# Start-up of the input projection: order of the norm statistics and second-half transposed copies on ScalarE and VectorE, and order of the hi/lo matmul passes on TensorE

A Trainium2 kernel in raw Bass, reviewed for correctness before it was run.

## The reference

~~~python
import jax, jax.numpy as jnp
from jax import lax
import numpy as np
D_MODEL = 1024
BATCH = 1
SEQ = 1024
DEPTH = 1
POOL_WIDTH = D_MODEL // 2
POOL_WINDOWS = (2, 4, 8, 16)
POOL_GROUP = POOL_WIDTH // len(POOL_WINDOWS)
LRU_WIDTH = D_MODEL - POOL_WIDTH
LRU_HEADS = 8
LRU_HEAD_DIM = LRU_WIDTH // LRU_HEADS
CONV_WIDTH = 4
LRU_C = 8.0
MIX_WIDTH = POOL_WIDTH + LRU_WIDTH
IN_WIDTH = POOL_WIDTH + 2 * LRU_WIDTH
D_FF = ((8 * D_MODEL // 3 + 255) // 256) * 256
EPS = 1e-6
kernel_name = "hymba_pool_rglru_block"
def rmsnorm(x, g):
    xf = x.astype(jnp.float32)
    y = xf * lax.rsqrt(jnp.mean(xf * xf, axis=-1, keepdims=True) + EPS)
    return (y * g.astype(jnp.float32)).astype(x.dtype)
def pool_mixer(u, pool_w, pool_scale):
    B, S, _ = u.shape
    uf = u.astype(jnp.float32)
    pos = jnp.arange(1, S + 1, dtype=jnp.float32)[None, :, None]
    outs = []
    for g, w in enumerate(POOL_WINDOWS):
        ug = uf[..., g * POOL_GROUP:(g + 1) * POOL_GROUP]
        cs = jnp.cumsum(ug, axis=1)
        lag = jnp.pad(cs[:, :S - w], ((0, 0), (w, 0), (0, 0)))
        mean = (cs - lag) / jnp.minimum(pos, float(w))
        outs.append(mean - ug)
    d = jnp.stack(outs, axis=2)
    y = jnp.einsum('bsgc,gcd->bsgd', d, pool_w.astype(jnp.float32)).reshape(B, S, POOL_WIDTH)
    return (y * pool_scale.astype(jnp.float32)).astype(u.dtype)
def causal_depthwise_conv(u, w, b):
    C = u.shape[-1]
    y = lax.conv_general_dilated(
        u, w[:, None, :].astype(u.dtype), window_strides=(1,),
        padding=[(CONV_WIDTH - 1, 0)], dimension_numbers=('NWC', 'WIO', 'NWC'),
        feature_group_count=C)
    return y + b.astype(u.dtype)
def _lin_combine(c1, c2):
    a1, b1 = c1
    a2, b2 = c2
    return a1 * a2, a2 * b1 + b2
def rg_lru(xc, w_a, b_a, w_i, b_i, lam):
    B, S, C = xc.shape
    xf = xc.astype(jnp.float32)
    xh = xf.reshape(B, S, LRU_HEADS, LRU_HEAD_DIM)
    r = jax.nn.sigmoid(jnp.einsum('bshc,hcd->bshd', xh, w_a.astype(jnp.float32)).reshape(B, S, C) + b_a.astype(jnp.float32))
    i = jax.nn.sigmoid(jnp.einsum('bshc,hcd->bshd', xh, w_i.astype(jnp.float32)).reshape(B, S, C) + b_i.astype(jnp.float32))
    log_a = -LRU_C * r * jax.nn.softplus(-lam.astype(jnp.float32))
    a = jnp.exp(log_a)
    mult = jnp.sqrt(jnp.maximum(-jnp.expm1(2.0 * log_a), 0.0))
    bterm = mult * (i * xf)
    _, h = lax.associative_scan(_lin_combine, (a, bterm), axis=1)
    return h.astype(xc.dtype)
def setup_inputs(seed: int = 0) -> dict:
    key = jax.random.key(seed)
    ks = jax.random.split(key, 24)
    f32 = jnp.float32
    def nrm(k, shape, fan_in):
        return jax.random.normal(k, shape, f32) * (fan_in ** -0.5)
    def gain(k, shape):
        return 1.0 + 0.05 * jax.random.normal(k, shape, f32)
    x = jax.random.normal(ks[0], (BATCH, SEQ, D_MODEL), f32)
    ln1_g = gain(ks[1], (DEPTH, D_MODEL))
    w_in = nrm(ks[2], (DEPTH, D_MODEL, IN_WIDTH), D_MODEL)
    pool_w = nrm(ks[3], (DEPTH, len(POOL_WINDOWS), POOL_GROUP, POOL_GROUP), POOL_GROUP)
    pool_scale = 1.0 + 0.1 * jax.random.normal(ks[4], (DEPTH, POOL_WIDTH), f32)
    conv_w = nrm(ks[5], (DEPTH, CONV_WIDTH, LRU_WIDTH), CONV_WIDTH)
    conv_b = 0.02 * jax.random.normal(ks[6], (DEPTH, LRU_WIDTH), f32)
    w_a = nrm(ks[7], (DEPTH, LRU_HEADS, LRU_HEAD_DIM, LRU_HEAD_DIM), LRU_HEAD_DIM)
    b_a = 0.02 * jax.random.normal(ks[8], (DEPTH, LRU_WIDTH), f32)
    w_i = nrm(ks[9], (DEPTH, LRU_HEADS, LRU_HEAD_DIM, LRU_HEAD_DIM), LRU_HEAD_DIM)
    b_i = 0.02 * jax.random.normal(ks[10], (DEPTH, LRU_WIDTH), f32)
    u = jax.random.uniform(ks[11], (DEPTH, LRU_WIDTH), f32, minval=0.9, maxval=0.999)
    s = u ** (1.0 / LRU_C)
    lam = jnp.log(s) - jnp.log1p(-s)
    gn_pool_g = gain(ks[12], (DEPTH, POOL_WIDTH))
    gn_lru_g = gain(ks[13], (DEPTH, LRU_WIDTH))
    w_out = nrm(ks[14], (DEPTH, MIX_WIDTH, D_MODEL), MIX_WIDTH)
    ln2_g = gain(ks[15], (DEPTH, D_MODEL))
    w_ffn_gate = nrm(ks[16], (DEPTH, D_MODEL, D_FF), D_MODEL)
    w_ffn_up = nrm(ks[17], (DEPTH, D_MODEL, D_FF), D_MODEL)
    w_ffn_down = nrm(ks[18], (DEPTH, D_FF, D_MODEL), D_FF)
    lnf_g = gain(ks[19], (D_MODEL,))
    return {"x": x, "ln1_g": ln1_g, "w_in": w_in, "pool_w": pool_w, "pool_scale": pool_scale,
            "conv_w": conv_w, "conv_b": conv_b, "w_a": w_a, "b_a": b_a, "w_i": w_i, "b_i": b_i,
            "lam": lam, "gn_pool_g": gn_pool_g, "gn_lru_g": gn_lru_g, "w_out": w_out,
            "ln2_g": ln2_g, "w_ffn_gate": w_ffn_gate, "w_ffn_up": w_ffn_up,
            "w_ffn_down": w_ffn_down, "lnf_g": lnf_g}
def reference(x, ln1_g, w_in, pool_w, pool_scale, conv_w, conv_b, w_a, b_a, w_i, b_i,
              lam, gn_pool_g, gn_lru_g, w_out, ln2_g, w_ffn_gate, w_ffn_up, w_ffn_down, lnf_g):
    h = x
    for l in range(DEPTH):
        n = rmsnorm(h, ln1_g[l])
        proj = n @ w_in[l]
        u_pool = proj[..., :POOL_WIDTH]
        u_lru = proj[..., POOL_WIDTH:POOL_WIDTH + LRU_WIDTH]
        u_gate = proj[..., POOL_WIDTH + LRU_WIDTH:]
        y_pool = pool_mixer(u_pool, pool_w[l], pool_scale[l])
        xc = causal_depthwise_conv(u_lru, conv_w[l], conv_b[l])
        y_lru = rg_lru(xc, w_a[l], b_a[l], w_i[l], b_i[l], lam[l]) * jax.nn.gelu(u_gate)
        mix = jnp.concatenate([rmsnorm(y_pool, gn_pool_g[l]), rmsnorm(y_lru, gn_lru_g[l])], axis=-1)
        h = h + mix @ w_out[l]
        n2 = rmsnorm(h, ln2_g[l])
        h = h + (jax.nn.silu(n2 @ w_ffn_gate[l]) * (n2 @ w_ffn_up[l])) @ w_ffn_down[l]
    return rmsnorm(h, lnf_g)
_drawn_inputs = setup_inputs
def setup_inputs(seed=0):
    import zlib
    import numpy as np
    out = dict(_drawn_inputs(seed))
    spreads = {}
    factors = {'b_a': 21.86, 'b_i': 8.0}
    for name, (base, spread) in spreads.items():
        noise = np.random.default_rng([zlib.crc32(name.encode()), seed]).standard_normal(out[name].shape)
        drawn = base * np.exp(spread * noise) if base else spread * noise
        out[name] = __import__('jax').numpy.asarray(drawn.astype(out[name].dtype))
    for name, factor in factors.items():
        out[name] = (out[name] * factor).astype(out[name].dtype)
    return out
~~~

## The kernel before

This version passed the check below.

Parts that the change does not touch are left out, as marked.

~~~python
from contextlib import ExitStack
import concourse.bass as bass
from concourse import mybir
F32 = mybir.dt.float32
F32R = mybir.dt.float32r
ALU = mybir.AluOpType
AX = mybir.AxisListType
ACT = mybir.ActivationFunctionType
P = 128
KIB = 1024
def hymba_pool_rglru_block(nc, x, ln1_g, w_in, pool_w, pool_scale, conv_w, conv_b, w_a, b_a, w_i, b_i,
                           lam, gn_pool_g, gn_lru_g, w_out, ln2_g, w_gate, w_up, w_down, lnf_g, out):
    S, D = x.shape[1], x.shape[2]
    HALF = S // 2
    TT = S // P
    KT = D // P
    GW = pool_w.shape[1] * pool_w.shape[2]
    GT = GW // P
    TAPS = conv_w.shape[1]
    HD = w_a.shape[2]
    F = w_gate.shape[2]
    FT = F // P
    NP = FT // 2
    KH = KT // 2
    PAD = 16
    WINDOWS = (2, 4, 8, 16)
    EPS = 1e-6
    LRU_C = 8.0
    COLS = list(range(GT, 2 * GT)) + list(range(GT)) + list(range(2 * GT, 3 * GT))
    NC_IN = len(COLS)
# ... lines 31 to 37 left out
    hid_ops = nc.dram_tensor("hid_ops", [NP, 7, P, HALF], F32, kind="Internal")
    with ExitStack() as ctx:
        BASE = (nc.sbuf_base + 255) // 256 * 256
        ctx.enter_context(nc.sbuf_tensor("arena", [P, 207 * 256], F32))
# ... lines 42 to 84 left out
        T_AT = {"T2": (T_hi23, 0, 1, 1), "T3": (T_hi23, 1, 0, 1), "T1": (T_hi14, 0, 0, 0), "T4": (T_hi14, 1, 1, 0)}
        gu_raw = [at(f"gu_raw{s}", 96 + 8 * s, [P, 2, KT, P]) for s in range(2)]
        RING = 4
        RING_AT = (184.25, 188.25, 192.25, 112)
# ... lines 89 to 111 left out
        FREE_END = [104, 106, 108, 110, 112, 114, 184.25, 186.25, 188.25]
        EARLY, STEPS = 4, 5
        RING_H = (FREE_RAW0 + FREE_END[0:1], FREE_B11[0:4] + FREE_END[1:2], FREE_B11[4:8] + FREE_END[2:3],
# ... lines 115 to 120 left out
        DN_AT = FREE_B21 + FREE_T3 + FREE_T1 + FREE_T4 + FREE_B22 + FREE_END[5:]
        DN_ORDER = [("11", k) for k in range(NP)] + [(b, k) for k in range(NP) for b in ("22", "12")] \
# ... lines 123 to 153 left out
        psum = [ctx.enter_context(nc.psum_tensor(f"bank{b}", [P, 512], F32)) for b in range(8)]
        pj, pg, pt = psum[0:4], psum[4:6], psum[6:8]
        def sem(name):
            return ctx.enter_context(nc.semaphore(name))
# ... lines 158 to 255 left out
        NROWS = row
# ... lines 257 to 262 left out
        def cols(c):
            return slice(c * P, (c + 1) * P)
        def half(i):
            return slice(i * HALF, (i + 1) * HALF)
        def padded(i):
# ... lines 268 to 271 left out
        OUT = [(q, m) for q in range(2) for m in range(TT)] + [(q, m) for m in range(TT) for q in (2, 3)]
        WO_ORDER = (0, 1, 3, 2)
# ... lines 274 to 281 left out
        PRODUCTS = ("M1", "M6", "M2", "M7", "M5", "M4", "M3")
        A_OF = {"M1": "A11", "M6": "S2", "M2": "A12", "M7": "S3", "M5": "S1", "M4": "A22", "M3": "S4"}
        CHAIN = {"M1": 0, "M2": 0, "M6": 1, "M7": 1, "M4": 1, "M5": 2, "M3": 2}
        OPENS = ("M1", "M6", "M5")
        M7_BANK = 7
        SECOND = ("M1", "M2", "M6", "M7", "M5", "M4", "M3")
# ... lines 288 to 291 left out
        NE = 4 + 7 * (FT - 1)
        def gu_count(f):
            return 32 * (f // 2 + 1) - 16 * (f % 2)
        ENTRIES = [(0, a) for a in ("A11", "A12", "A21", "A22")] \
            + [(f, A_OF[pr]) for f in range(1, FT) for pr in products(f)]
        T_HI = [(t, g) for t in ("T2", "T3", "T1", "T4") for g in range(2)]
# ... lines 298 to 305 left out
        WSUMS = ("S1", "S3", "S2", "S4")
# ... lines 307 to 320 left out
        NSTEP = 7 * NP
        DSUM_AT = {}
# ... lines 323 to 325 left out
        DSUMS = [nk for s in sorted(DSUM_AT) for nk in DSUM_AT[s]]
        DIRECT = NP - 1
# ... lines 328 to 331 left out
        DSUM_OF = {"M6": "T2", "M7": "T3", "M5": "T1", "M4": "T4"}
        def dsum_count(name, k):
            return DSUMS.index((name, k)) + 1
        D_BLOCK = {"M1": "11", "M6": "11", "M2": "21", "M7": "12", "M5": "12", "M4": "11", "M3": "22"}
        H_STORE = ("A11", "S2", "A12", "S3", "S1", "A22", "S4")
        D_QUAD = {"M6": (0, 1), "M2": (0, 0), "M7": (1, 1), "M5": (1, 1), "M4": (1, 0), "M3": (0, 1)}
        TAIL_K = range(NP - 4, NP)
        ADD_AT = {NP * (PRODUCTS.index(pr) + 1) + STEPS - 1 + m: (pr, m)
                  for pr in ("M6", "M2", "M7", "M5", "M4") for m in range(4)}
        KEEP_QUADS = ((0, 1), (1, 1), (1, 0))
        KEEP_AT = {NP + STEPS - 1: 1, NP + STEPS: 1, NP + STEPS + 1: 1, NP + STEPS + 2: 2, NP + STEPS + 3: 2,
                   NP + STEPS + 4: 2, NP + STEPS + 5: 2, NP + STEPS + 6: 1}
        FIN_ORDER = [4, 5, 6, 7, 0, 1, 2, 3]
        def quad(m, th, dh):
            return h[:, 4 * th + m, 512 * dh:512 * dh + 512]
        BATCHES = ((4, 6), (6, TT), (0, 4))
        NB = len(BATCHES)
        X_ORDER = ((6, 7, 4, 5, 0, 1, 2, 3), tuple(range(KT)))
        def xt_bank(i, k):
            return psum[4 + k if k < 4 else ((2, 3, 0, 1), (5, 6, 7, 5))[i][k - 4]]
        def x_count(i, k):
            return KT * i + X_ORDER[i].index(k) + 1
        def gate_bank(n):
# ... lines 355 to 359 left out
        UNITS = [(0, 0), (1, 0), (2, 0), (0, 1), (1, 1), (2, 1)] + [(c, i) for c in range(3, NC_IN) for i in range(2)]
# ... lines 361 to 364 left out
        def w_before(c):
            return {3: 1, 4: 0}[c] if c in (3, 4) else c - 2
        def w_count(c):
            return c + 2
        def w_loads(c):
            return len([j for j in range(c + 1) if j % 2 == c % 2 and j != 2])
        U_BY_ACT = [(c, i) for c in range(NC_IN) for i in range(2) if i == 1 or not POOL0 <= c < GATE0]
# ... lines 372 to 375 left out
        NCONST = 3 + 4 + PAD
        block = ctx.enter_context(nc.Block())
        @block.sync
        def _(sp_q):
            def load_w_in(c):
                if c >= 3:
                    sp_q.wait_ge(w_hi_ok, w_count(w_before(c)))
                    sp_q.wait_ge(w_lo_ok, w_count(w_before(c)))
                sp_q.dma_start(w_tiles(c)[0], w_in_v[:, :, cols(COLS[c])])\
                    .then_inc(w2_in if c == 2 else w_in_slot[c % 2], 16)
# ... lines 386 to 429 left out
            for j, q in enumerate(WO_ORDER):
                if j == 0:
                    sp_q.wait_ge(w_hi_ok, w_count(NC_IN - 1))
                    sp_q.wait_ge(w_lo_ok, w_count(NC_IN - 1))
                else:
                    sp_q.wait_ge(wo_hi_ok, j)
# ... lines 436 to 522 left out
        def _(pool):
            steps = 0
            def step(ins):
                nonlocal steps
                steps += 1
                ins.then_inc(zeroed, 1)
                pool.wait_ge(zeroed, steps)
            step(pool.memset(ident[:], 0.0))
# ... lines 531 to 551 left out
            def nT_lo_a(m):
                pool.wait_ge(raw_ok, 2 * m + 1)
                pool.wait_ge(n_hi_ok, 2 * (TT + m) + 1)
                pool.tensor_tensor(nT_lo[:, 0:KH, cols(m)], raw[0][:, :, cols(m)], f32(nT_hi[:, 0:KH, cols(m)]),
                                   ALU.subtract).then_inc(nlo_a_ok, 1)
            def split_entry(n):
# ... lines 558 to 579 left out
        def _(act):
            def split_w(c):
                raw_, hi_, _ = w_tiles(c)
                if c == 2:
                    act.wait_ge(w2_in, 16)
                elif c == 1:
                    act.wait_ge(w_in_slot[1], 16)
                else:
                    act.wait_ge(w_in_slot[c % 2], 16 * w_loads(c))
                    act.wait_ge(proj_ok, after(w_before(c)))
                act.copy(hi_, raw_).then_inc(w_hi_ok, 1)
            def split_first(b):
                act.wait_ge(w0_right_in if b else w_in_slot[0], 16)
                k = slice(KH * b, KH * (b + 1))
                act.copy(w_hi[0][:, k], w_raw[:, 0, k]).then_inc(w_hi_ok, 1)
            def x_hi(i, k):
                act.wait_ge(xT_ok, x_count(i, k))
                act.activation(nT_hi[:, k, half(i)], xt_bank(i, k)[:], ACT.Copy, scale=g_col[:, k:k + 1])\
                    .then_inc(n_hi_ok, 1)
            def nT_hi_part(n):
                for b in range(2):
                    act.wait_ge(xT_ok, 2 * n + b + 1)
                    bank = pt_of(n)[b]
                    if n >= TT:
                        act.copy(raw[b][:, :, cols(n % TT)], bank[:].rearrange("p (k n) -> p k n", k=4))\
                            .then_inc(raw_ok, 1)
                    act.copy(nT_hi[:, 4 * b:4 * b + 4, cols(n % TT)],
                             bank[:].rearrange("p (k n) -> p k n", k=4)).then_inc(n_hi_ok, 1)
            def squares(n, t, scratch):
                if sq_pos(n) > 0:
                    act.wait_ge(sq_ok, sq_pos(n))
                src_ = h[:, t, :] if n < TT or n >= 2 * TT else h[:, t, :].rearrange("p (a b) -> p a b", a=KH)
                act.activation(scratch, src_, ACT.Square, accum_out=ssq[:, n:n + 1]).then_inc(sq_ok, 1)
            def norm_sqrt(n, lo, hi):
                act.wait_ge(var_ok, n)
                act.activation(sd[:, lo:hi], var[:, lo:hi], ACT.Sqrt).then_inc(sd_ok, 1)
            def x_squares(t):
                act.wait_ge(x_in[t], 16)
                squares(t, t, sumA[:, PAD:])
            act.dma_start(g_rows[:], ln1_g.rearrange("o (k p) -> (o k) p", p=P)).then_inc(g_rows_in, 16)
            act.wait_ge(consts, 2)
            act.activation(early[:], ones[:], ACT.Sqrt)
            act.wait_ge(gT_ok, 1)
            act.copy(g_col[:], psum[2][:, 0:KT]).then_inc(g_col_ok, 1)
            act.wait_ge(g_col_ok, 1)
            split_first(1)
            for k in X_ORDER[0][0:4]:
                x_hi(0, k)
            split_first(0)
            for k in X_ORDER[0][4:8]:
                x_hi(0, k)
            split_w(1)
            act.wait_ge(consts, NCONST)
            x_squares(4)
            x_squares(5)
            norm_sqrt(1, *BATCHES[0])
            split_w(2)
            x_squares(6)
            x_squares(7)
            norm_sqrt(2, *BATCHES[1])
            for t in range(4):
                x_squares(t)
            norm_sqrt(3, *BATCHES[2])
            act.wait_ge(vT_ok, 1)
            act.copy(vec[:, 0:NROWS], psum[3][:, 0:NROWS]).then_inc(vec_ok, 1)
            for k in range(KT):
                x_hi(1, k)
            act.wait_ge(bcast_ok, 1)
            act.copy(rb[:], pg[0][:]).then_inc(rb_ok, 1)
            act.wait_ge(abs_ok, 1)
            act.activation(sp[:, 1], sp[:, 0], ACT.Exp, scale=-1.0).then_inc(exp_ok, 1)
            def evacuate(c, i):
                u = position(c, i)
                act.wait_ge(proj_ok, u + 1)
                if i == 0 and c >= 2:
                    if c < POOL0 + 2:
                        act.wait_ge(xc_ok, c - 1)
                    elif c < GATE0 + 2:
                        act.wait_ge(d_ok, c - 1 - POOL0)
                    else:
                        act.wait_ge(lmul_ok, c - 1 - GATE0)
                if i == 0:
                    act.wait_ge(u_first_ok, c + 1)
                if c < POOL0:
                    if i == 0 and c == 0:
                        act.wait_ge(vec_ok, 1)
                    if i == 0 and c >= 2:
                        act.wait_ge(gates_ok, 4 * (c - 1))
                        act.wait_ge(ix_ok, 2 * c - 3)
                    if i == 0:
                        src_ = ub[c % 2][:, padded(0)]
                    else:
                        src_ = pj[u % 4][:]
                        act.copy(ub[c % 2][:, padded(i)], src_)
                    act.activation(xc[c % 2][:, half(i)], src_, ACT.Identity,
                                   bias=v("conv_b", c), scale=v("conv_w", (TAPS - 1) * GT + c)).then_inc(u_ok, 1)
                elif c < GATE0:
                    if i == 1:
                        act.copy(ub[c % 2][:, padded(i)], pj[u % 4][:]).then_inc(u_ok, 1)
                else:
                    src_ = ub[c % 2][:, padded(0)] if i == 0 else pj[u % 4][:]
                    act.activation(ub[c % 2][:, padded(i)], src_, ACT.Gelu_apprx_tanh).then_inc(u_ok, 1)
            def sigmoids(j, i):
                for g, (dst, bias) in enumerate(((rg[:], "b_a"), (ig_ring[j % 2], "b_i"))):
# ... lines 684 to 687 left out
                    if i == 0 and g == 1 and j > 1:
                        act.wait_ge(scan_ok, j - 1)
                    act.activation(dst[:, half(i)], gate_bank(n)[:], ACT.Sigmoid, bias=v(bias, j)).then_inc(gate_evac, 1)
            def decay(j):
                act.wait_ge(gate_evac, 4 * j + 4)
# ... lines 693 to 703 left out
            def pool_squares(p):
                for i in range(2):
# ... lines 706 to 713 left out
                    dst = ssum[0] if p == 0 else ssq_next
                    act.activation(dst[:, half(i)], pg[w % 2][:], ACT.Square, scale=v("pool_scale", p))\
                        .then_inc(psq_ok, 1)
            def pool_weights_hi():
# ... lines 718 to 731 left out
            def split_wo(q):
                act.wait_ge(wo_in, 16 * (WO_ORDER.index(q) + 1))
                if q == 0:
                    act.wait_ge(poolmm_ok, 2 * GT)
                elif q == 1:
                    act.wait_ge(qsum_ok, 2)
                elif q == 2:
                    act.wait_ge(op_ok, TT)
                else:
# ... lines 741 to 804 left out
            def hi_entry(n):
# ... lines 806 to 808 left out
                else:
                    if f == 1:
                        act.wait_ge(gate_1_in, 16)
                    if n > 5:
                        act.wait_ge(gu_in[f % 2], gu_count(f))
                    elif f == 0:
                        act.wait_ge(gu_in[0], gu_count(0))
                if n < 4:
                    act.wait_ge(op_ok, 2 * TT)
                elif n < 7:
                    act.wait_ge(op_ok, 4 * TT)
                elif n == 7:
                    act.wait_ge(ent_ok, done(4))
                elif n == 8:
                    act.wait_ge(xT_ok, 4 * TT)
                else:
# ... lines 825 to 999 left out
            for s in range(EARLY, NSTEP):
# ... lines 1001 to 1011 left out
                if 0 <= s - 6 * NP - STEPS - 1 < 4:
                    j = s - 6 * NP - STEPS - 1
                    act.wait_ge(d_evac, 16 + j + 1)
                    squares(2 * TT + j, FIN_ORDER[j], fin_sq[:])
            norm_sqrt(NB + 2 + TT + 1, 2 * TT, 2 * TT + 4)
            scale_out(0)
            scale_out(1)
# ... lines 1019 to 1036 left out
        def _(dve):
            steps = finished = 0
            def step(ins):
                nonlocal steps
                steps += 1
                ins.then_inc(dve_step, 1)
                dve.wait_ge(dve_step, steps)
            def rsqrt(var_, sd_, out_, tmp_, ready=None):
# ... lines 1045 to 1053 left out
                else:
# ... lines 1055 to 1057 left out
                    dve.wait_ge(ready, finished)
            def variance(lo, hi):
                dve.wait_ge(sq_ok, sq_pos(hi - 1) + 1)
                dve.tensor_scalar(var[:, lo:hi], ssq[:, lo:hi], 1.0 / D, EPS, ALU.mult, ALU.add).then_inc(var_ok, 1)
# ... lines 1062 to 1072 left out
            def x_lo(i, k):
                dve.wait_ge(n_hi_ok, x_count(i, k))
                dst = nT_hi[:, k, half(i)]
                dve.scalar_tensor_tensor(out=nT_lo[:, k, half(i)], in0=xt_bank(i, k)[:], scalar=g_col[:, k:k + 1],
                                         in1=f32(dst), op0=ALU.mult, op1=ALU.subtract).then_inc(n_lo_ok, 1)
            def x_scale(t):
                dve.tensor_scalar(xs[t - 4][:], h[:, t, :], rstd[:, t:t + 1], None, ALU.mult).then_inc(xs_ok, 1)
            def split_first(b):
                dve.wait_ge(w_hi_ok, 2 - b)
                k = slice(KH * b, KH * (b + 1))
                dve.tensor_tensor(w_lo[0][:, k], w_raw[:, 0, k], f32(w_hi[0][:, k]), ALU.subtract).then_inc(w_lo_ok, 1)
            def split_w(c):
                raw_, hi_, lo_ = w_tiles(c)
                dve.wait_ge(w_hi_ok, w_count(c))
                dve.tensor_tensor(lo_, raw_, f32(hi_), ALU.subtract).then_inc(w_lo_ok, 1)
            def first_half(c):
                u = position(c, 0)
                dve.wait_ge(proj_ok, u + 1)
                dve.wait_ge(rb_ok, 1)
                if c == 2:
                    dve.wait_ge(xc_ok, 1)
                dve.tensor_tensor(ub[c % 2][:, padded(0)], pj[u % 4][:], rb[:], ALU.mult).then_inc(u_first_ok, 1)
            dve.wait_ge(g_col_ok, 1)
            split_first(1)
            for k in X_ORDER[0][0:4]:
                x_lo(0, k)
            split_first(0)
            for k in X_ORDER[0][4:8]:
                x_lo(0, k)
            split_w(1)
            dve.wait_ge(consts, NCONST)
            variance(*BATCHES[0])
            norm_rsqrt(1, *BATCHES[0])
            x_scale(4)
            x_scale(5)
            split_w(2)
            variance(*BATCHES[1])
            norm_rsqrt(2, *BATCHES[1])
            x_scale(6)
            x_scale(7)
            variance(*BATCHES[2])
            x_lo(1, 0)
            x_lo(1, 1)
            norm_rsqrt(3, *BATCHES[2])
            x_lo(1, 2)
            for t in range(4):
                dve.tensor_scalar(diag[:, cols(t)], ident[:], rstd[:, t:t + 1], None, ALU.mult).then_inc(diag_ok, 1)
            for k in range(3, KT):
                x_lo(1, k)
            dve.wait_ge(vec_ok, 1)
            L0 = vec[:, VEC["lam"]:VEC["lam"] + GT]
            dve.scalar_tensor_tensor(out=sp[:, 0], in0=L0, scalar=-1.0, in1=L0, op0=ALU.mult, op1=ALU.max)\
                .then_inc(abs_ok, 1)
            first_half(0)
            first_half(1)
            sp_e, sp_1, sp_2, sp_acc, sp_pos = (sp[:, k] for k in range(1, 6))
            def softplus_first():
                dve.wait_ge(exp_ok, 1)
                step(dve.tensor_scalar(sp_1, sp_e, 2.0, None, ALU.add))
                step(dve.reciprocal(sp_1, sp_1))
                step(dve.tensor_tensor(sp_1, sp_1, sp_e, ALU.mult))
                step(dve.tensor_tensor(sp_2, sp_1, sp_1, ALU.mult))
                step(dve.tensor_scalar(sp_acc, sp_2, 1.0 / 19, None, ALU.mult))
                softplus_terms(17, 9)
            def softplus_terms(first, last):
                for k in range(first, last - 1, -2):
                    step(dve.scalar_tensor_tensor(out=sp_acc, in0=sp_acc, scalar=1.0 / k, in1=sp_2,
                                                  op0=ALU.add, op1=ALU.mult))
            def softplus_last():
                L = vec[:, VEC["lam"]:VEC["lam"] + GT]
                softplus_terms(7, 3)
                step(dve.scalar_tensor_tensor(out=sp_acc, in0=sp_acc, scalar=1.0, in1=sp_1, op0=ALU.add, op1=ALU.mult))
                step(dve.tensor_scalar(sp_pos, L, -1.0, 0.0, ALU.mult, ALU.max))
                step(dve.scalar_tensor_tensor(out=sp_acc, in0=sp_acc, scalar=2.0, in1=sp_pos, op0=ALU.mult, op1=ALU.add))
                dve.tensor_scalar(sp[:, 6], sp_acc, LRU_C / 2, None, ALU.mult).then_inc(decay_ok, 1)
                dve.tensor_scalar(sp[:, 7], sp_acc, -LRU_C, None, ALU.mult).then_inc(decay_ok, 1)
            def convolve(j):
                dve.wait_ge(u_first_ok, j + 1)
                dve.wait_ge(u_ok, u_count(j))
                for k in range(TAPS - 1):
                    off = PAD - (TAPS - 1) + k
                    ins = dve.scalar_tensor_tensor(out=xc[j % 2][:], in0=ub[j % 2][:, off:off + S],
                                                   scalar=v("conv_w", k * GT + j), in1=xc[j % 2][:],
                                                   op0=ALU.mult, op1=ALU.add)
                    if k < TAPS - 2:
                        step(ins)
                ins.then_inc(xc_ok, 1)
            def recur(j):
                dve.wait_ge(t2_ok, j + 1)
# ... lines 1162 to 1194 left out
            def window_mean(p):
# ... lines 1196 to 1200 left out
                cur = sumB if p == 0 else sumA
                late = src[:, PAD - w:PAD - w + S]
                if p == 0:
                    step(dve.tensor_tensor(cur[:, PAD:], src[:, PAD:], src[:, PAD - 1:PAD - 1 + S], ALU.add))
                else:
                    step(dve.tensor_tensor_scan(cur[:, PAD:], src[:, PAD:], late, 0.0, ALU.add, ALU.subtract))
                if p >= 2:
                    dve.wait_ge(poolmm_ok, 2 * (p - 1))
# ... lines 1209 to 1214 left out
            def pool_output(p):
                for i in range(2):
                    w = 2 * p + i
                    dve.wait_ge(psq_ok, w + 1)
                    dve.tensor_scalar(y[0][:, p, half(i)], pg[w % 2][:], v("pool_scale", p), v("gn_pool", p),
                                      ALU.mult, ALU.mult).then_inc(pool_y, 1)
            def gate_lru(g):
# ... lines 1222 to 1236 left out
            def quadrant_matrices():
# ... lines 1238 to 1240 left out
                for m in range(TT):
                    ins = dve.tensor_reduce(own[:, m], ident[:].rearrange("p (b i) -> p b i", b=4), AX.X, ALU.add)
                step(ins)
                step(dve.tensor_scalar(own[:], own[:], 1.0 / GW, None, ALU.mult))
            def quadrant_sums(g):
# ... lines 1246 to 1258 left out
            for c in range(NC_IN):
# ... lines 1260 to 1279 left out
                if c == POOL0:
# ... lines 1281 to 1285 left out
                    scan(c - 2)
                elif 0 <= c - 2 < GT:
                    recur(c - 2)
                if c > POOL0 + 2:
# ... lines 1290 to 1293 left out
                if c < POOL0:
# ... lines 1295 to 1297 left out
                    if c == 0:
                        first_half(2)
                        softplus_last()
                        split_w(3)
                elif c < GATE0:
                    if c == GATE0 - 1:
                        split_w(c + 2)
# ... lines 1305 to 1317 left out
            def add_projection(n):
# ... lines 1319 to 1321 left out
                dve.wait_ge(op_ok, n + 1)
                dve.scalar_tensor_tensor(out=dst, in0=pj[n % 4][:], scalar=grstd[:, g * TT + m:g * TT + m + 1],
                                         in1=dst, op0=ALU.mult, op1=ALU.add).then_inc(op_evac, 1)
            for n in range(2 * TT):
# ... lines 1326 to 1339 left out
            def nT_lo_b(m):
                dve.wait_ge(raw_ok, 2 * m + 2)
                dve.wait_ge(n_hi_ok, 2 * (TT + m) + 2)
                dve.tensor_tensor(nT_lo[:, KH:KT, cols(m)], raw[1][:, :, cols(m)], f32(nT_hi[:, KH:KT, cols(m)]),
                                  ALU.subtract).then_inc(nlo_b_ok, 1)
# ... lines 1345 to 1457 left out
            for f in range(1, FT):
# ... lines 1459 to 1467 left out
                elif f == 2:
                    hidden_sums(0)
                    weight_sums(3, ("S1",))
                elif f + 1 < FT:
                    weight_sums(f + 1, ("S1",))
                dve.wait_ge(ent_ok, done(entry(f, "M7")))
# ... lines 1474 to 1530 left out
            def add_down(pr, m):
# ... lines 1532 to 1539 left out
                if pr == "M5":
                    dve.wait_ge(d_evac, 8 + m + 1)
                bank = psum[(4 if CHAIN[pr] == 1 else 0) + m]
                dve.tensor_tensor(dst, bank[:], dst, ALU.add).then_inc(d_evac, 1)
            def gain_first(m):
                dve.wait_ge(g_scaled_ok, 1)
# ... lines 1546 to 1596 left out
            for s in range(NSTEP):
# ... lines 1598 to 1615 left out
                if s >= NSTEP - 3:
                    gain_whole(s - NSTEP + 3)
            variance(2 * TT, 2 * TT + 4)
            end_rsqrt(NB + 2 + TT + 1, 2 * TT, 2 * TT + 4)
            scale_whole(3)
# ... lines 1621 to 1639 left out
        def _(pe):
            def three_pass(bank, pairs, between=()):
                n = len(pairs)
                for k, (s_hi, s_lo, m_hi, m_lo) in enumerate(pairs):
                    pe.matmul(bank, s_lo, m_hi, start=(k == 0), stop=False)
                    pe.matmul(bank, s_hi, m_lo, start=False, stop=False)
                    ins = pe.matmul(bank, s_hi, m_hi, start=False, stop=(k == n - 1))
                    if k in between:
                        between[k]()
                return ins
            def first_transposes(t):
                pe.wait_ge(x_in[t], 16)
                for k in X_ORDER[0]:
                    if t == 0 and k == 4:
                        pe.wait_ge(g_col_ok, 1)
                    ins = pe.transpose(xt_bank(0, k)[:, cols(t)], h[:, t, cols(k)], ident[:])
                    if t == 3:
                        ins.then_inc(xT_ok, 1)
            def second_transposes(t, ks):
                pe.wait_ge(xs_ok, t - 3)
                for k in ks:
                    if k >= 4 and t == 4:
                        pe.wait_ge(n_lo_ok, x_count(1, k - 3))
                    ins = pe.transpose(xt_bank(1, k)[:, cols(t - 4)], xs[t - 4][:, cols(k)], ident[:])
                    if t == TT - 1:
                        ins.then_inc(xT_ok, 1)
            def transposes(n, xs):
                pe.wait_ge(xs_ok, n - 3)
                for b in range(2):
                    if n == TT:
                        pe.wait_ge(var_ok, NB + 2)
                    if n > TT:
                        pe.wait_ge(n_hi_ok, 2 * (n - 1) + b + 1)
                    for k in range(4):
                        ins = pe.transpose(pt_of(n)[b][:, cols(k)], xs[n % 2][:, cols(4 * b + k)], ident[:])
                    ins.then_inc(xT_ok, 1)
            def project(c, i, between=()):
                u = position(c, i)
                if i == 0 and c > 0:
                    pe.wait_ge(w_lo_ok, w_count(c))
                if u >= 4:
                    c_, i_ = UNITS[u - 4]
                    if i_ == 0:
                        pe.wait_ge(u_first_ok, c_ + 1)
                    else:
                        pe.wait_ge(u_ok, u_count(c_))
                if (c, i) == (0, 1):
                    pe.wait_ge(vec_ok, 1)
                _, hi_, lo_ = w_tiles(c)
                for n, k in enumerate(X_ORDER[i]):
                    n_hi, n_lo = nT_hi[:, k, half(i)], nT_lo[:, k, half(i)]
                    if (c, i) == (0, 0) and n in (0, 4):
                        pe.wait_ge(w_lo_ok, 1 + n // 4)
                    if c == 0:
                        pe.wait_ge(n_lo_ok, x_count(i, k))
                    pe.matmul(pj[u % 4][:], hi_[:, k], n_lo, start=(n == 0), stop=False)
                    pe.matmul(pj[u % 4][:], lo_[:, k], n_hi, start=False, stop=False)
                    ins = pe.matmul(pj[u % 4][:], hi_[:, k], n_hi, start=False, stop=(n == KT - 1))
                    if n in between:
                        between[n]()
                ins.then_inc(proj_ok, 1)
            def quartered_gates(j, i):
                n = 4 * j + 2 * i
                if i == 0:
                    pe.wait_ge(xc_ok, j + 1)
                    pe.wait_ge(turned_in, 32 * (j + 1))
                if n == 0:
                    pe.wait_ge(small_in, 16 * 5)
                    pe.wait_ge(rb_ok, 1)
                if j > 0 and i == 0:
                    pe.wait_ge(gate_evac, 4 * j)
                for b in range(2):
                    for g in range(2):
                        src = xc[j % 2] if b == g else xc_turned
                        ins = pe.matmul(gate_bank(n + g)[heads(b), :], gate_w[heads(g), j, heads(b)], src[heads(g), half(i)],
                                        start=True, stop=True)
                        if b == 1:
                            ins.then_inc(gates_ok, 1)
            def pool_product(p):
                pe.wait_ge(pw_lo_ok, 1)
                pe.wait_ge(pd_lo_ok, p + 1)
                for i in range(2):
                    w = 2 * p + i
                    if p == 0:
                        pe.wait_ge(gate_evac, 4 * GT - 1 + i)
                    else:
                        pe.wait_ge(pool_y, w - 1)
                    three_pass(pg[w % 2][:], [(pw_hi[:, p], pw_lo[:, p], pd_hi[p][:, half(i)],
                                               pd_lo[p % 2][:, half(i)])]).then_inc(poolmm_ok, 1)
            def group_sums(g):
                pe.wait_ge(qsum_ok, g + 1)
                pe.matmul(pt[g][:, 0:4 * TT], add_quads[:], qsum[g][:], start=True, stop=True).then_inc(ss_ok, 1)
            def project_out(n):
                q, m = OUT[n]
                hi, lo = y_parts(q // 2, m)
                if q in (0, 2):
                    pe.wait_ge(ys_lo_ok, TT * (q // 2) + m + 1)
# ... lines 1737 to 1744 left out
                else:
                    pe.wait_ge(op_evac, n - 3)
                three_pass(pj[n % 4][:], [(hi[:, k], lo[:, k], wo_hi[q][:, k], wo_low(q, k))
                                          for k in range(GT)]).then_inc(op_ok, 1)
            pe.wait_ge(consts, 1)
            pe.wait_ge(g_rows_in, 16)
            pe.transpose(psum[2][:, 0:KT], g_rows[:], ident[0:KT, 0:KT]).then_inc(gT_ok, 1)
            for t in range(4):
                first_transposes(t)
# ... lines 1754 to 1779 left out
            for n in range(4 * TT):
# ... lines 1781 to 1784 left out
                if q == 2 and m >= 2:
                    transposes(TT + m - 2, xs2)
            def product(bank, pairs, opens, closes):
                n = len(pairs)
                for j, (s_hi, s_lo, m_hi, m_lo) in enumerate(pairs):
                    pe.matmul(bank, s_lo, m_hi, start=(opens and j == 0), stop=False, skip_group_check=True)
                    pe.matmul(bank, s_hi, m_lo, start=False, stop=False, skip_group_check=True)
                    ins = pe.matmul(bank, s_hi, m_hi, start=False, stop=(closes and j == n - 1),
                                    skip_group_check=True)
                return ins
            def b_block(name, k):
                if name[0] == "T":
                    tile, j, b, t = T_AT[name]
                    return tile[:, k, half(j)], T_lo[b][:, k, half(t)]
                kk, t = (int(name[1]) - 1) * KH + k, int(name[2]) - 1
                return nT_hi[:, kk, half(t)], nT_lo[:, kk, half(t)]
            def weight_tile(n, k):
                return hi_of(n)[:, k], lo_of(n)[:, k]
            B_OF = {"M1": "B11", "M6": "T2", "M2": "B21", "M7": "T3", "M5": "T1", "M4": "T4", "M3": "B22"}
            def gate_up_product(f, pr):
# ... lines 1805 to 1813 left out
                if pr == "M6" and f >= 2:
                    if f == 2:
                        pe.wait_ge(hid1_ok, 1)
                    elif f == 3:
                        pe.wait_ge(silu1_ok, 2)
                    else:
                        pe.wait_ge(c21_ok, f - 2)
                if pr == "M5" and f >= 2:
                    if f == 2:
                        pe.wait_ge(silu2_ok, 1)
                    elif f == 3:
                        pe.wait_ge(c21_ok, 1)
                    else:
                        pe.wait_ge(c12_ok, f - 2)
                if f == 1 and pr in ("M5", "M7"):
                    pe.wait_ge(n_hi_ok, 4 * TT)
                if f == 1 and B_OF[pr][0] == "T":
                    pe.wait_ge(t_lo_ok, 2 * ("T2", "T3", "T1", "T4").index(B_OF[pr]) + 2)
# ... lines 1832 to 1842 left out
            for t in range(2):
# ... lines 1844 to 1848 left out
                for w in range(2):
                    for kh in range(2):
                        n = 2 * w + kh
                        if t == 0:
# ... lines 1853 to 1855 left out
                            if n == 3:
                                transposes(2 * TT - 1, xs2)
                        ins = product(psum[2 * t + w][:], [(*weight_tile(n, k), *b_block(f"B{kh + 1}{t + 1}", k))
                                                           for k in range(KH)], kh == 0, kh == 1)
                        if t == 1:
                            ins.then_inc(ent_ok, 1)
                    if t == 0:
                        ins.then_inc(f0_ok, 1)
            for f in range(1, FT):
                for pr in products(f):
# ... lines 1866 to 1870 left out
            for i, pr in enumerate(PRODUCTS):
                set_ = 4 if CHAIN[pr] == 1 else 0
                for k in range(NP):
# ... lines 1874 to 1878 left out
                    for m in range(4):
                        if k == 0:
# ... lines 1881 to 1892 left out
                            if pr in ("M7", "M5", "M4", "M3"):
                                pe.wait_ge(d_evac, {"M7": 0, "M5": 4, "M4": 8, "M3": 12}[pr] + m + 1)
                        ins = product(psum[set_ + m][:], [down_pair(s, m)], pr in OPENS and k == 0,
                                      pr in ("M2", "M4") and k == NP - 1)
                    ins.then_inc(step_ok, 1)
            for m in range(3):
                product(psum[m][:], [down_pair(6 * NP + k, m) for k in TAIL_K], False, True).then_inc(tail_ok, 1)
            def half_pair(s, c):
                j = s % STEPS
# ... lines 1902 to 1908 left out
_INS = ["x", "ln1_g", "w_in", "pool_w", "pool_scale", "conv_w", "conv_b", "w_a", "b_a", "w_i", "b_i", "lam",
        "gn_pool_g", "gn_lru_g", "w_out", "ln2_g", "w_ffn_gate", "w_ffn_up", "w_ffn_down", "lnf_g"]
def kernel(**inputs):
# ... lines 1912 to 1916 left out
    for name in _INS:
        a = np.ascontiguousarray(inputs[name])
        arrays[f"in_{name}"] = a
        args.append(nc.dram_tensor(f"in_{name}", a.shape, mybir.dt.from_np(a.dtype), kind="ExternalInput").ap())
    shape = inputs["x"].shape
    args.append(nc.dram_tensor("out_dram", shape, F32, kind="ExternalOutput").ap())
# ... lines 1923 to 1926 left out
~~~

## The change

The change shortens the stall at the start of the kernel. ScalarE and VectorE produce the first two second-half slices of the transposed input before they finish the last batch of norm statistics, so that TensorE can reuse those PSUM banks sooner. In `project`, each k step now runs the pass that needs only the hi parts first, then weight-lo, then activation-lo, in unit (0, 0) with a wait in front of each operand. Unit (1, 0) starts as soon as its hi weights exist and runs all its weight-lo passes at the end of the group.

~~~diff
--- before.py
+++ after.py
@@ -636,14 +636,17 @@
             split_w(2)
             x_squares(6)
             x_squares(7)
             norm_sqrt(2, *BATCHES[1])
-            for t in range(4):
+            for t in range(3):
                 x_squares(t)
-            norm_sqrt(3, *BATCHES[2])
             act.wait_ge(vT_ok, 1)
             act.copy(vec[:, 0:NROWS], psum[3][:, 0:NROWS]).then_inc(vec_ok, 1)
-            for k in range(KT):
+            x_hi(1, 0)
+            x_hi(1, 1)
+            x_squares(3)
+            norm_sqrt(3, *BATCHES[2])
+            for k in range(2, KT):
                 x_hi(1, k)
             act.wait_ge(bcast_ok, 1)
             act.copy(rb[:], pg[0][:]).then_inc(rb_ok, 1)
             act.wait_ge(abs_ok, 1)
@@ -1109,11 +1112,11 @@
             variance(*BATCHES[1])
             norm_rsqrt(2, *BATCHES[1])
             x_scale(6)
             x_scale(7)
-            variance(*BATCHES[2])
             x_lo(1, 0)
             x_lo(1, 1)
+            variance(*BATCHES[2])
             norm_rsqrt(3, *BATCHES[2])
             x_lo(1, 2)
             for t in range(4):
                 dve.tensor_scalar(diag[:, cols(t)], ident[:], rstd[:, t:t + 1], None, ALU.mult).then_inc(diag_ok, 1)
@@ -1674,9 +1677,11 @@
                         ins = pe.transpose(pt_of(n)[b][:, cols(k)], xs[n % 2][:, cols(4 * b + k)], ident[:])
                     ins.then_inc(xT_ok, 1)
             def project(c, i, between=()):
                 u = position(c, i)
-                if i == 0 and c > 0:
+                if (c, i) == (1, 0):
+                    pe.wait_ge(w_hi_ok, w_count(1))
+                elif i == 0 and c > 1:
                     pe.wait_ge(w_lo_ok, w_count(c))
                 if u >= 4:
                     c_, i_ = UNITS[u - 4]
                     if i_ == 0:
@@ -1685,19 +1690,32 @@
                         pe.wait_ge(u_ok, u_count(c_))
                 if (c, i) == (0, 1):
                     pe.wait_ge(vec_ok, 1)
                 _, hi_, lo_ = w_tiles(c)
+                bank = pj[u % 4][:]
+                late = (c, i) == (1, 0)
                 for n, k in enumerate(X_ORDER[i]):
                     n_hi, n_lo = nT_hi[:, k, half(i)], nT_lo[:, k, half(i)]
                     if (c, i) == (0, 0) and n in (0, 4):
+                        pe.wait_ge(w_hi_ok, 1 + n // 4)
+                    if (c, i) == (0, 0) and n == 0:
+                        pe.wait_ge(n_lo_ok, x_count(i, k))
+                    if c == 0:
+                        pe.wait_ge(n_hi_ok, x_count(i, k))
+                    pe.matmul(bank, hi_[:, k], n_hi, start=(n == 0), stop=False)
+                    if (c, i) == (0, 0) and n in (0, 4):
                         pe.wait_ge(w_lo_ok, 1 + n // 4)
+                    if not late:
+                        pe.matmul(bank, lo_[:, k], n_hi, start=False, stop=False)
                     if c == 0:
                         pe.wait_ge(n_lo_ok, x_count(i, k))
-                    pe.matmul(pj[u % 4][:], hi_[:, k], n_lo, start=(n == 0), stop=False)
-                    pe.matmul(pj[u % 4][:], lo_[:, k], n_hi, start=False, stop=False)
-                    ins = pe.matmul(pj[u % 4][:], hi_[:, k], n_hi, start=False, stop=(n == KT - 1))
+                    ins = pe.matmul(bank, hi_[:, k], n_lo, start=False, stop=(not late and n == KT - 1))
                     if n in between:
                         between[n]()
+                if late:
+                    pe.wait_ge(w_lo_ok, w_count(1))
+                    for k in range(KT):
+                        ins = pe.matmul(bank, lo_[:, k], nT_hi[:, k, half(0)], start=False, stop=(k == KT - 1))
                 ins.then_inc(proj_ok, 1)
             def quartered_gates(j, i):
                 n = 4 * j + 2 * i
                 if i == 0:
~~~

## The check

The check is the build for the chip, then a run in the instruction-level simulator with its race detector on. The run must end, and the outputs must be finite and agree with the reference within bounds. The ways it can end:

A. it passes
B. a data race: two accesses to the same memory (SBUF, PSUM or DRAM) that nothing orders, a PSUM bank conflict among them
C. a semaphore race: a wait that different increments can meet, or an increment or clear that is not ordered with a wait and can change what the wait sees
D. deadlock or hang: instructions wait on each other for ever, whether the build finds the cycle, the simulator stops, or the run times out
E. NaN or inf turns up in an output or on the way
F. wrong values: finite, but they differ from the reference by more than the check allows
G. a read of memory that was never written or still holds another tile's data, or an access out of bounds
H. the build refuses the kernel: no space, an operand or instruction that the hardware rules do not allow, or a check of the builder such as low-precision accumulation
I. the chip stops the program with an error

## The review, before the run

**PSUM banks that `project` overwrites (highest risk).** Unit (0,0) writes `psum[0]`, which still holds `xt_bank(0, 6)`. The first matmul now needs only hi operands, so waiting on `n_hi_ok` alone would let it overwrite the bank while `x_lo(0, 6)` reads it.
- The added `if (c, i) == (0, 0) and n == 0: pe.wait_ge(n_lo_ok, x_count(i, k))` closes this. `x_count(0, 6)` is 1, the increment of exactly that `x_lo`, which itself ran after `x_hi`.
- Units (1,0) and (2,0) write `psum[1]` and `psum[2]`, holding slices 7 and 4. By then unit (0,0) has waited `n_lo_ok` up to 8.
- Unit (0,1) writes `psum[3]`. Slice 5 is drained by the same count, and the vector transpose is covered by `pe.wait_ge(vec_ok, 1)`, which stands.

**Operands of each matmul.**
- Unit (0,0): n = 0 uses k = 6, in the weight half split first (`w_hi_ok` 1). n = 4 uses k = 0, in the other half (`w_hi_ok` 2). The `w_lo_ok` waits of 1 and 2 precede the `lo_` matmul.
- For c = 0, `n_hi_ok` precedes both `n_hi` matmuls and `n_lo_ok` precedes the `n_lo` matmul.
- Unit (1,0): `w_count(1)` is 3. `w_hi_ok` reaches 3 after two `split_first` and `split_w(1)`. The final loop waits for `w_lo_ok` 3, counted the same way on VectorE.
- Unit (1,1) and c = 2 onward are covered by program order or by the unchanged `w_lo_ok` wait.

**Accumulation.** All three products appear once per k. `start` is only on n = 0. In the late unit, `stop` moves to the last `lo_` matmul, and `ins` is that matmul, so `proj_ok` still marks the end. Weight reuse through `proj_ok` therefore still covers the late reads of `w_lo[1]`. For c = 0, `between` hooks still run after the step's `n_lo_ok` wait. In (1,0) a hook would no longer follow `w_lo_ok` 3, but the x slices it may overwrite were drained in unit (0,0).

**Deadlock from the reordering.**
- ScalarE now does squares 0–2, `vT_ok`, `x_hi(1,0)`, `x_hi(1,1)`, squares 3, `norm_sqrt(3)`. VectorE does `x_lo(1,0)`, `x_lo(1,1)`, `variance`, `norm_rsqrt(3)`, `x_lo(1,2)`.
- `x_hi(1,1)` needs `xT_ok` 10, which needs `xs_ok` 4. `x_scale(7)` is earlier on VectorE and depends only on batch 2.
- `variance` waits for squares 3, which follows only `x_hi(1,1)`. `norm_sqrt(3)` waits for `var_ok` 3, which follows only `x_lo(1,1)`. There is no cycle.
- Slice 4 reuses bank 5 after `n_lo_ok` 10, which is now reached before the statistics. Slice 5 needs `x_lo(1,2)`, which is reachable.
- The old VectorE order already put `x_lo(1,0)` and `x_lo(1,1)` before `norm_rsqrt(3)`. TensorE's hidden code therefore cannot need `diag` before the vector transpose or the first second-half transposes.

**Counts and scratch.**
- Squares keep the order 4, 5, 6, 7, 0, 1, 2, 3, so `sq_pos` and `var_ok` 1, 2, 3 stay valid. `sumA` rewrites are still serialised by `sq_ok`.
- `n_hi_ok` and `n_lo_ok` still rise in `x_count` order, each from a single engine here.
- `vec_ok` no longer implies that squares 3 is done. VectorE reaches its own `vec_ok` wait only after `x_lo(1,7)`, and TensorE uses it only for `psum[3]`.

**Numerics.** Only the fp32 addition order changes.

**Least trusted:** the omitted TensorE lines that place the `between` hooks, the vector transpose and the broadcast. A wait there on the last statistics batch before the second-half transposes could close a cycle. Nothing shown suggests one.

Chances: A 91%, B 3%, C 1%, D 3%, E 0.3%, F 1%, G 0.3%, H 0.3%, I 0.1%.

Forecast: A.

## The result

The version passed the check. It also gave the right result on a Trainium2 chip.

## An earlier try

An earlier version of this change failed with a data race:

~~~text
PsumBankConflict: PSUM bank conflict (core 0): PE WRITE(bank0) and the earlier DVE READ(bank0) both use PSUM bank 0, partitions 0-31, and nothing orders them: the earlier instruction is DVE instruction #2 and engine PE is only synchronized with DVE instructions through #0. Two engines may not access one 2048-byte PSUM bank within the same 32-partition quadrant at the same time, reads included and whether or not their bytes overlap (here partitions 0-127 on DVE and 0-127 on PE): the bank is one single-ported RAM per partition and the hardware does not arbitrate. On trn2 the NEFF runs to completion and NRT reports TRAINIUM_NC_ERROR_TYPE_PSUM_COLLISION (NRT_EXEC_COMPLETED_WITH_ERR, code 1004), a colliding read can return corrupted data and a colliding Activation or DVE write is mostly dropped; measured for every pairing of a PE write, an Activation read or write and a DVE read or write in one block, clean across quadrants and across banks. Order the two with a semaphore wait, or put them on different banks. (neuron-cc's scheduler fences such pairs, in a pass concourse does not run; Tile serializes the accesses to each PSUM bank.)
[cut]
~~~

From that version to this one:

~~~diff
--- before.py
+++ after.py
@@ -1691,18 +1691,20 @@
                 if (c, i) == (0, 1):
                     pe.wait_ge(vec_ok, 1)
                 _, hi_, lo_ = w_tiles(c)
                 bank = pj[u % 4][:]
                 late = (c, i) == (1, 0)
                 for n, k in enumerate(X_ORDER[i]):
                     n_hi, n_lo = nT_hi[:, k, half(i)], nT_lo[:, k, half(i)]
                     if (c, i) == (0, 0) and n in (0, 4):
                         pe.wait_ge(w_hi_ok, 1 + n // 4)
+                    if (c, i) == (0, 0) and n == 0:
+                        pe.wait_ge(n_lo_ok, x_count(i, k))
                     if c == 0:
                         pe.wait_ge(n_hi_ok, x_count(i, k))
                     pe.matmul(bank, hi_[:, k], n_hi, start=(n == 0), stop=False)
                     if (c, i) == (0, 0) and n in (0, 4):
                         pe.wait_ge(w_lo_ok, 1 + n // 4)
                     if not late:
                         pe.matmul(bank, lo_[:, k], n_hi, start=False, stop=False)
                     if c == 0:
                         pe.wait_ge(n_lo_ok, x_count(i, k))
~~~

## Which parts matter

Each of these was run through the same check:

- the change without its part at lines 640 to 645 (from `for t in range(4):`) of the kernel before: deadlocked ("DeadlockException: Deadlock detected! / simulate(): machine quiescent with 26 timeline(s) still parked — deadlock: /   core 0 I-1055: parked on SemWait { wait: SyncWait { sync_type: semaphore, id: 205, ant_name: Some("var_ok"), wait_mode: sem_ge_imm, wait_value: Some(3), wait_reg: None }, receive_overhead_ns: 8 }")
- the change without its part at lines 1678 to 1678 (from `if i == 0 and c > 0:`) of the kernel before: passed the check
- the change without its part at lines 1692 to 1700 (from `pe.wait_ge(w_lo_ok, 1 + n // 4)`) of the kernel before: failed with a data race ("RaceCondition: Single-core race (core 0) / READ(w_lo1_56) without proper synchronization with prior op WRITE(w_lo1_56) which is DVE instruction #11, but this READ is only synchronized with DVE instructions through #10. / Prior Instruction I-2784 : DVE TensorTensor wait:S[w_hi_ok]>=3 out=[dt.float32r@w_lo1_56_set:[[1024, 128], [1, 1024]]] in=[dt.float32@w_raw_52_set+1024:[[2048, 128], [1, 1024]], dt.float32@w_hi1_54_set:[[1024, 128], [1, 1024]]] op=AluOpType.subtract  update:S[w_lo_ok]++1")

## Why

**First write to bank 0.** `xt_bank(0, 6)` is `psum[0]`, and `x_lo(0, 6)` reads it on VectorE. Unit (0, 0) has u = 0 and writes `pj[0]`, the same bank.

In the kernel before, the first matmul took `n_lo`, so its operand wait on `n_lo_ok` also proved that the bank had been drained. The new order opens with `hi_` times `n_hi`, which needs no lo operand. The drain therefore needs its own line: `if (c, i) == (0, 0) and n == 0:` with `pe.wait_ge(n_lo_ok, x_count(i, k))`. `x_count(0, 6)` is 1, the increment of that very `x_lo`.

The earlier try lacked these two lines and nothing else. It failed with a PSUM bank conflict between a PE write and the read by "DVE instruction #2". Counting VectorE from the top, `split_first(1)` is #1 and `x_lo(0, 6)` is #2, so the report names this pair.

**The next banks.** Units (1, 0) and (2, 0) write `psum[1]` and `psum[2]`, which held slices 7 and 4. Unit (0, 1) writes `psum[3]`, which held slice 5 and later the vector transpose. Unit (0, 0) waits `n_lo_ok` at each k, up to 8, so all first-half slices are drained by then. `pe.wait_ge(vec_ok, 1)` covers the vector copy.

**Weight lo of column 1.** Unit (1, 0) now starts on `pe.wait_ge(w_hi_ok, w_count(1))`, which is 3. This is safe because its lo passes moved behind `pe.wait_ge(w_lo_ok, w_count(1))`.

With the loop body put back and the early start kept, the run raced: `w_lo1_56` was read while PE was synchronised with VectorE only through #10. #10 is the eighth first-half `x_lo`, and #11 is `split_w(1)`. Leaving out only the part at line 1678 passed. The old wait for `w_lo_ok` 3 implies `w_hi_ok` 3, because VectorE's `split_w` waits for it. So the early start is not needed for a right result, while a wait for `w_lo_ok` 3 in front of the first `lo_` pass of unit (1, 0) is needed once the early start is there.

**Statistics order.** VectorE now runs `x_lo(1, 0)`, `x_lo(1, 1)`, then `variance(*BATCHES[2])`. `x_lo(1, 0)` waits for `n_hi_ok` 9, so ScalarE must issue `x_hi(1, 0)` before it waits for that variance. The new ScalarE order does: both `x_hi`, `x_squares(3)`, then `norm_sqrt(3)`.

With the ScalarE part left out, `norm_sqrt(3)` stands before `x_hi(1, 0)`. ScalarE parks on `var_ok` 3. The increment is VectorE's `variance`, which stands after `x_lo(1, 0)`, and that waits for ScalarE's `x_hi(1, 0)`. The run deadlocked with a parked wait on `var_ok` of value 3, the value that `norm_sqrt(3)` waits for. The opposite half, new ScalarE order with old VectorE order, was not run.

**Sums.** `start` is still true only at n = 0, and all three products appear once per k. In the late unit `ins` is the last `lo_` matmul, so `proj_ok` marks the true end of the group and of the reads of `w_lo`. Only the order of addition changes, and the outputs stayed within bounds.

**Not settled.** The call sites of the `between` hooks are left out; the passing run covers them, not the reading. No timing is shown, so whether the reorder gains anything is open.

## On a chip

The version also gave the right result on a Trainium2 chip, so nothing is known to be open for it. A right chip result alone would be weaker evidence about bank ordering than the simulator's check: the Trainium skill page "PSUM — Partial Sum Buffer" says the hardware neither stalls nor arbitrates on a bank conflict, so an unordered pair can come out right on a run in which the accesses happen to fall apart and in the intended order. The earlier try is not shown on a chip.

## The review in hindsight

The forecast was right, and the deciding step was the first one. The review saw that a first matmul with only hi operands would let TensorE write `psum[0]` while `x_lo(0, 6)` still read it. It then matched `x_count(0, 6)` = 1 to that exact instruction. The earlier try confirms the danger as described.

Its second closing step also agrees with a run: the `lo_` matmuls of unit (1, 0) depend on the trailing `w_lo_ok` 3, and the old body with the early start raced on `w_lo1_56`.

On deadlock it traced both engines' new orders and found no cycle, which held. It did not say that the two moves are a pair, so that the VectorE move alone would hang; the run shows this. That is an omission about a variant, not an error about the version under review. The place it trusted least, the omitted hooks on TensorE, caused no trouble.

## What to carry to other kernels

When matmul passes are reordered, ask what each moved operand wait was also protecting. A wait for a lo operand can be the only proof that the PSUM bank has been read out, and the new first writer of the bank then needs that wait, or another that proves the same read, in front of it, unless it is put on a different bank. When a start is relaxed from a later semaphore to an earlier one, find every remaining read of the later product and put its wait in front of it. When one engine's work is moved across a two-engine handshake, replay both orders together: here the VectorE move without the ScalarE move deadlocked.
